# A change to a kernel

A Trainium2 kernel in Tile. Each change is traced through the code before it is run; then its result is given, and at the end why.

## The inputs

From the reference program:

~~~python
D_MODEL = 1024
BATCH = 1
SEQ = 256
DEPTH = 2
CTX_LEN = 256
GRID_W = 64
MLA_HEADS = 8
MLA_NOPE = 64
MLA_ROPE = 32
MLA_V = 64
MLA_QK = MLA_NOPE + MLA_ROPE
Q_LORA = 768
KV_LORA = 256
NA_HEADS = 8
NA_DIM = 64
NA_KH = 8
NA_KW = 16
D_FF = 4 * D_MODEL
N_BRANCH = 2
ROPE_BASE = 10000.0
ROPE_PAIRS = MLA_ROPE // 4
EPS = 1e-6
Q_BLOCK = 128
OFF_CQ = N_BRANCH * D_MODEL
OFF_CKV = OFF_CQ + Q_LORA
OFF_KR = OFF_CKV + KV_LORA
OFF_NA = OFF_KR + MLA_ROPE
IN_COLS = OFF_NA + 3 * NA_HEADS * NA_DIM
kernel_name = "hybrid_mla_natten_dit_trunk"
_drawn_inputs = setup_inputs
def setup_inputs(seed: int = 0) -> dict:
    key = jax.random.key(seed)
    ks = jax.random.split(key, 24)
    L = DEPTH
    gain = lambda k, n: 1.0 + _normal(k, (L, n), 0.1)
    return {
        "x": _normal(ks[0], (BATCH, SEQ, D_MODEL), 1.0),
        "c": _normal(ks[1], (BATCH, D_MODEL), 1.0),
        "ctx": _normal(ks[2], (BATCH, CTX_LEN, D_MODEL), 1.0),
        "c_ctx": _normal(ks[3], (D_MODEL,), 1.0),
        "w_ada": _normal(ks[4], (L, D_MODEL, 6 * D_MODEL), D_MODEL ** -0.5),
        "b_ada": _normal(ks[5], (L, 6 * D_MODEL), 0.02),
        "g_attn": gain(ks[6], D_MODEL),
        "w_in": _normal(ks[7], (L, D_MODEL, IN_COLS), D_MODEL ** -0.5),
        "g_qa": gain(ks[8], Q_LORA),
        "w_uq": _normal(ks[9], (L, Q_LORA, MLA_HEADS * MLA_QK), Q_LORA ** -0.5),
        "g_kva": gain(ks[10], KV_LORA),
        "w_ukv": _normal(ks[11], (L, KV_LORA, MLA_HEADS * (MLA_NOPE + MLA_V)), KV_LORA ** -0.5),
        "g_mla_q": gain(ks[12], MLA_QK),
        "g_mla_k": gain(ks[13], MLA_QK),
        "g_na_q": gain(ks[14], NA_DIM),
        "g_na_k": gain(ks[15], NA_DIM),
        "rpb": _normal(ks[16], (L, NA_HEADS, 2 * NA_KH - 1, 2 * NA_KW - 1), 0.1),
        "w_mla_o": _normal(ks[17], (L, MLA_HEADS * MLA_V, D_MODEL), (MLA_HEADS * MLA_V) ** -0.5),
        "w_na_o": _normal(ks[18], (L, NA_HEADS * NA_DIM, D_MODEL), (NA_HEADS * NA_DIM) ** -0.5),
        "w_out": _normal(ks[19], (L, D_MODEL, D_MODEL), D_MODEL ** -0.5),
        "g_mlp": gain(ks[20], D_MODEL),
        "w_ff1": _normal(ks[21], (L, D_MODEL, D_FF), D_MODEL ** -0.5),
        "w_ff2": _normal(ks[22], (L, D_FF, D_MODEL), D_FF ** -0.5),
    }
def setup_inputs(seed=0):
    import zlib
    import numpy as np
    out = dict(_drawn_inputs(seed))
    spreads = {}
    factors = {'g_attn': 3.37,
     'g_qa': 8.0,
     'g_kva': 3.461,
     'g_mla_q': 8.0,
     'g_mla_k': 8.0,
     'g_na_q': 8.0,
     'g_na_k': 8.0,
     'rpb': 8.0}
    for name, (base, spread) in spreads.items():
        noise = np.random.default_rng([zlib.crc32(name.encode()), seed]).standard_normal(out[name].shape)
        drawn = base * np.exp(spread * noise) if base else spread * noise
        out[name] = __import__('jax').numpy.asarray(drawn.astype(out[name].dtype))
    for name, factor in factors.items():
        out[name] = (out[name] * factor).astype(out[name].dtype)
    return out
~~~

## The kernel

This version passes the check below.

~~~python
from contextlib import ExitStack
import concourse.bass as bass
import concourse.tile as tile
from concourse import mybir
from concourse._compat import with_exitstack
F32 = mybir.dt.float32
F32R = mybir.dt.float32r
AF = mybir.ActivationFunctionType
ALU = mybir.AluOpType
AX = mybir.AxisListType.X
D = 1024
KD = 8
DEPTH = 2
LC = 256
LX = 256
TT = LC + LX
GW = 64
ROWS = LX // GW
NH = 8
NOPE = 64
RD = 32
HD = 64
QK = NOPE + RD
QL = 768
KVL = 256
DFF = 4096
OFF_CQ = 2 * D
OFF_CKV = OFF_CQ + QL
OFF_KR = OFF_CKV + KVL
OFF_NA = OFF_KR + RD
RW = 31
RPB = 15 * RW
EPS = 1e-6
NRAW, NHL, NTMP = 5, 3, 5
NG0 = 6
NSP = (3, 3, 3)
QSC = float(QK) ** -0.5
NSC = float(HD) ** -0.5
@with_exitstack
def trunk(ctx: ExitStack, tc, t):
    nc = tc.nc
    PSUM = bass.MemoryType.PSUM
    const = ctx.enter_context(tc.tile_pool(name="const", bufs=1))
    wp = ctx.enter_context(tc.tile_pool(name="w", bufs=1))
    act = ctx.enter_context(tc.tile_pool(name="act", bufs=1))
    sp = ctx.enter_context(tc.tile_pool(name="sp", bufs=1))
    pp = ctx.enter_context(tc.tile_pool(name="pp", bufs=1, space=PSUM))
    BANKS = {"A": 3, "B": 2, "C": 2, "D": 1}
    def ps(tag):
        return pp.tile([128, 512], F32, tag="ps" + tag, name="ps" + tag, bufs=BANKS[tag])
    cyc = [0]
    def psx():
        cyc[0] += 1
        return ps("ABACBAC"[cyc[0] % 7])
    ident = const.tile([128, 128], F32, name="ident")
    nc.sync.dma_start(out=ident, in_=t["ident"])
    rev = const.tile([128, 128], F32, name="rev")
    wmask = const.tile([128, GW], F32, name="wmask")
    ropec = const.tile([128, 2, 2, RD], F32, name="ropec")
    ropeq = const.tile([128, DEPTH, 2, 2, RD], F32, name="ropeq")
    gqr = const.tile([128, DEPTH, RD], F32, name="gqr")
    gkr = const.tile([128, DEPTH, RD], F32, name="gkr")
    gcm = const.tile([QK, DEPTH], F32, name="gcm")
    gcn = const.tile([128, DEPTH], F32, name="gcn")
    def bc(ap2d):
        return bass.AP(tensor=ap2d.tensor, offset=ap2d.offset, ap=[[0, 128]] + list(ap2d.ap))
    ones = const.tile([128, 3], F32, name="ones")
    nc.vector.memset(ones[:, 0:1], 1.0 / D)
    nc.vector.memset(ones[:, 1:2], 1.0 / QL)
    nc.vector.memset(ones[:, 2:3], 1.0 / KVL)
    mhalf = const.tile([128, 1], F32, name="mhalf")
    nc.vector.memset(mhalf, -0.5)
    NPR = 48 + 8 + 8 + 6 + 2
    prow = [const.tile([NPR, 128], F32, name=f"prow{l}") for l in range(DEPTH)]
    crow = const.tile([16, 128], F32, name="crow")
    pT = const.tile([128, DEPTH, NPR], F32, name="pT")
    cT = const.tile([128, 16], F32, name="cT")
    xT_d = tc.dram_tile([128, KD, TT], F32, name="xT_d")
    g_d = tc.dram_tile([128, 16, TT], F32, name="g_d")
    def mm3(out, sh, sl, mh, ml, first, last):
        nc.tensor.matmul(out, sh, mh, start=first, stop=False)
        nc.tensor.matmul(out, sh, ml, start=False, stop=False)
        nc.tensor.matmul(out, sl, mh, start=False, stop=last)
    def raw_tile():
        return wp.tile([128, 1024], F32, tag="raw", name="raw", bufs=NRAW)
    def hl_tile():
        hi = wp.tile([128, 1024], F32R, tag="whi", name="whi", bufs=NHL)
        lo = wp.tile([128, 1024], F32R, tag="wlo", name="wlo", bufs=NHL)
        return hi, lo
    def v3(tl, k, n):
        return tl[:, : k * n].rearrange("p (k n) -> p k n", k=k)
    def wraw(w, k0, kc, c0, cols, alt=None):
        raw = v3(alt() if alt else raw_tile(), kc, cols)
        nc.sync.dma_start(
            out=raw,
            in_=w[k0 * 128:(k0 + kc) * 128, c0:c0 + cols].rearrange("(k p) f -> p k f", p=128),
        )
        return raw
    def wsplit(src, k, n):
        hi, lo = hl_tile()
        hi, lo = v3(hi, k, n), v3(lo, k, n)
        nc.scalar.activation(out=hi, in_=src, func=AF.Copy)
        nc.vector.tensor_tensor(out=lo, in0=src, in1=hi.bitcast(F32), op=ALU.subtract)
        return hi, lo
    def proj_a(w, k0, kc, f0, nf, moves, cols, evac, bank=None):
        mh, ml = moves
        N = cols.stop - cols.start
        per = 8 // kc
        for f in range(0, nf, per):
            raw = wraw(w, k0, kc, (f0 + f) * 128, per * 128)
            h, lo = wsplit(raw, kc, per * 128)
            for j in range(per):
                fs = slice(j * 128, (j + 1) * 128)
                o = (ps(bank[(f + j) % len(bank)]) if bank else psx())[:, :N]
                for k in range(kc):
                    mm3(o, h[:, k, fs], lo[:, k, fs], mh(k)[:, cols], ml(k)[:, cols], k == 0, k == kc - 1)
                evac(f + j, o)
                flush()
                if tick[0]:
                    ntick[0] += 1
                    if ntick[0] % tick[0] == 0 and len(fill) > keep[0]:
                        filler(1, "BC"[ntick[0] // tick[0] % 2])
    tick, ntick, keep = [0], [0], [0]
    def rsqrt(dst, src):
        n = 1
        for d in src.shape[1:]:
            n *= d
        e = mhalf[:, 0:1].to_broadcast([128, n])
        return nc.gpsimd.tensor_tensor(out=dst, in0=src, in1=e, op=ALU.pow)
    silu = const.tile([128, KD, 32], F32, name="silu")
    modT = [const.tile([128, 48, 2], F32, name=f"modT{l}") for l in range(DEPTH)]
    A1 = [const.tile([128, KD, 2], F32, name=f"A1_{l}") for l in range(DEPTH)]
    A2 = [const.tile([128, KD, 2], F32, name=f"A2_{l}") for l in range(DEPTH)]
    G1 = [const.tile([128, KD, 2], F32, name=f"G1_{l}") for l in range(DEPTH)]
    def ada_unit(l, j, f, bank="C", alt=None, defer=False):
        c0 = j * 8 + f
        o = ps(bank)
        for r in range(2):
            raw = wraw(t["w_ada"][l], r * 4, 4, c0 * 128, 256, alt)
            for g in range(4):
                k = r * 4 + g
                nc.tensor.matmul(
                    o[32 * g:32 * g + 32, :256], silu[:, k], raw[:, g],
                    start=(r == 0), stop=(r == 1),
                    tile_position=(0, 32 * g),
                )
        s = sp.tile([128, 256], F32, tag="ada", name="ada", bufs=2)
        nc.scalar.activation(out=s, in_=o[:, :256], func=AF.Copy)
        def second():
            o2 = ps(bank)
            for b in range(2):
                nc.tensor.transpose(o2[:, b * 128:(b + 1) * 128], s[:, b * 128:(b + 1) * 128], ident)
            m = modT[l][:, c0:c0 + 2, :]
            nc.vector.tensor_reduce(
                out=m, in_=o2[:, :256].rearrange("p (b g z) -> p b z g", b=2, g=4)[:, :, 0:2, :],
                op=ALU.add, axis=AX,
            )
            nc.vector.tensor_tensor(
                out=m, in0=m, in1=pT[:, l, c0:c0 + 2].unsqueeze(2).to_broadcast([128, 2, 2]), op=ALU.add)
            if j in (1, 4):
                go = 48 if j == 1 else 56
                A = (A1 if j == 1 else A2)[l]
                nc.vector.scalar_tensor_tensor(
                    out=A[:, f:f + 2, :], in0=m, scalar=1.0,
                    in1=pT[:, l, go + f:go + f + 2].unsqueeze(2).to_broadcast([128, 2, 2]),
                    op0=ALU.add, op1=ALU.mult)
            if j == 2:
                nc.vector.tensor_scalar(out=G1[l][:, f:f + 2, :], in0=m, scalar1=0.5, scalar2=None, op0=ALU.mult)
        if not defer:
            return second()
        ada_late.append(second)
    ada_late = []
    def r_tok(acc, T, col):
        nt = T // 128
        o = ps("D")
        for i in range(nt):
            nc.tensor.matmul(o[:, i:i + 1], acc[:, i * 128:(i + 1) * 128], ones[:, col:col + 1],
                             start=True, stop=True)
        ms = sp.tile([128, 4], F32, tag="ms", name="ms", bufs=2)
        nc.vector.tensor_scalar(out=ms[:, :nt], in0=o[:, :nt], scalar1=EPS, scalar2=None, op0=ALU.add)
        r = sp.tile([128, 4], F32, tag="rt", name="rt", bufs=4)
        rsqrt(r[:, :nt], ms[:, :nt])
        return r
    def r_bcast(r, T):
        o = ps("D")
        for i in range(T // 128):
            nc.tensor.matmul(o[:, i * 128:(i + 1) * 128], r[:, i:i + 1].to_broadcast([128, 128]), ident,
                             start=True, stop=True)
        return o
    def sumsq(xT, T):
        acc = sp.tile([128, TT], F32, tag="acc", name="acc", bufs=2)
        for k in range(KD):
            sq = sp.tile([128, TT], F32, tag="tmp", name="sq", bufs=NTMP)
            if k == 0:
                nc.scalar.activation(out=acc[:, :T], in_=xT[:, k, :], func=AF.Square)
            else:
                nc.scalar.activation(out=sq[:, :T], in_=xT[:, k, :], func=AF.Square)
                nc.vector.tensor_tensor(out=acc[:, :T], in0=acc[:, :T], in1=sq[:, :T], op=ALU.add)
        return acc
    def norm_apply(k, xT, R, A, SH, hh, hl, streams):
        T = streams[-1][1].stop
        u = sp.tile([128, TT], F32, tag="tmp", name="u", bufs=NTMP)
        for s, c in streams:
            nc.vector.scalar_tensor_tensor(out=u[:, c], in0=xT[:, k, c], scalar=A[:, k, s:s + 1],
                                           in1=R[:, c], op0=ALU.mult, op1=ALU.mult)
        for s, c in streams:
            nc.scalar.activation(out=hh[:, k, c], in_=u[:, c], func=AF.Identity, bias=SH[:, k, s:s + 1])
        for s, c in streams:
            nc.vector.scalar_tensor_tensor(out=hl[:, k, c], in0=u[:, c], scalar=SH[:, k, s:s + 1],
                                           in1=hh[:, k, c].bitcast(F32), op0=ALU.add, op1=ALU.subtract)
    def atile(tag, T=TT, dt=F32R, n=8):
        a = act.tile([128, 4096], dt, tag=tag, name=tag, bufs=2 if tag in "hG" else 1)
        return a[:, :n * T].rearrange("p (k n) -> p k n", k=n)
    def load_rows(l, eng):
        o = 0
        for src, n in ((t["b_ada"][l], 48), (t["g_attn"][l], 8), (t["g_mlp"][l], 8), (t["g_qa"][l], 6),
                       (t["g_kva"][l], 2)):
            eng.dma_start(out=prow[l][o:o + n, :], in_=src.rearrange("(r q) -> r q", q=128))
            o += n
    def rows_t(l):
        o = ps("D")
        nc.tensor.transpose(o[:, :NPR], prow[l], ident[:NPR, :NPR])
        nc.vector.tensor_copy(pT[:, l, :], o[:, :NPR])
    warm = const.tile([128, 1], F32, name="warm")
    nc.scalar.activation(out=warm, in_=mhalf, func=AF.Exp)
    nc.sync.dma_start(out=crow[0:8, :], in_=t["c"][0].rearrange("(r q) -> r q", q=128))
    nc.sync.dma_start(out=crow[8:16, :], in_=t["c_ctx"].rearrange("(r q) -> r q", q=128))
    pre_ctx = ExitStack()
    xpool = pre_ctx.enter_context(tc.tile_pool(name="pre", bufs=1))
    xT = xpool.tile([128, KD, TT], F32, name="xT")
    gcm2 = xpool.tile([NOPE, DEPTH], F32, name="gcm2")
    gcn2 = xpool.tile([128, DEPTH], F32, name="gcn2")
    xrow = act.tile([128, 4096], F32, tag="G", name="xrow", bufs=2).rearrange("p (i d) -> p i d", i=4)
    for i in range(4):
        src = t["ctx"] if i < 2 else t["x"]
        nc.gpsimd.dma_start(out=xrow[:, i], in_=src[0, (i % 2) * 128:(i % 2 + 1) * 128, :])
    load_rows(0, nc.scalar)
    o = ps("D")
    nc.tensor.transpose(o[:, :16], crow, ident[:16, :16])
    nc.vector.tensor_copy(cT, o[:, :16])
    nc.vector.memset(silu, 0.0)
    e = const.tile([128, 16], F32, name="e")
    nc.scalar.activation(out=e, in_=cT, func=AF.Exp, scale=-1.0)
    nc.vector.tensor_scalar(out=e, in0=e, scalar1=1.0, scalar2=None, op0=ALU.add)
    nc.vector.reciprocal(out=e, in_=e)
    for z in range(2):
        cs = slice(8 - 8 * z, 16 - 8 * z)
        nc.vector.tensor_tensor(out=silu[:, :, z], in0=cT[:, cs], in1=e[:, cs], op=ALU.mult)
    rows_t(0)
    def late_consts():
        dma = nc.gpsimd.dma_start
        dma(out=gqr, in_=bc(t["g_mla_q"][:, NOPE:QK]))
        dma(out=gkr, in_=bc(t["g_mla_k"][:, NOPE:QK]))
        dma(out=ropec, in_=t["rope"])
        dma(out=gcm[0:NOPE, :], in_=t["g_mla_q"][:, 0:NOPE].rearrange("l d -> d l"))
        dma(out=gcm2, in_=t["g_mla_k"][:, 0:NOPE].rearrange("l d -> d l"))
        for z in (0, HD):
            dma(out=gcn[z:z + HD, :], in_=t["g_na_q"].rearrange("l d -> d l"))
            dma(out=gcn2[z:z + HD, :], in_=t["g_na_k"].rearrange("l d -> d l"))
        dma(out=rev, in_=t["rev"])
        dma(out=wmask, in_=t["wmask"])
        load_rows(1, nc.gpsimd)
        keep, v = tc.keep_in_program_order, nc.vector
        keep(v.memset(gcm[NOPE:QK, :], 1.0))
        keep(v.tensor_scalar(out=gqr, in0=gqr, scalar1=QSC, scalar2=None, op0=ALU.mult))
        keep(v.scalar_tensor_tensor(out=gcm[0:NOPE], in0=gcm[0:NOPE], scalar=QSC, in1=gcm2, op0=ALU.mult, op1=ALU.mult))
        keep(v.scalar_tensor_tensor(out=gcn, in0=gcn, scalar=NSC, in1=gcn2, op0=ALU.mult, op1=ALU.mult))
        for l in range(DEPTH):
            keep(v.tensor_tensor(out=ropeq[:, l].rearrange("p a b d -> p (a b) d"),
                                 in0=ropec.rearrange("p a b d -> p (a b) d"),
                                 in1=gqr[:, l, :].unsqueeze(1).to_broadcast([128, 4, RD]), op=ALU.mult))
    ss0 = const.tile([128, 4], F32, name="ss0")
    for i in range(4):
        junk = xpool.tile([128, D], F32, tag="junk", name="junk", bufs=1)
        nc.scalar.activation(out=junk, in_=xrow[:, i], func=AF.Square, accum_out=ss0[:, i:i + 1])
    nc.vector.tensor_scalar(out=ss0, in0=ss0, scalar1=1.0 / D, scalar2=EPS, op0=ALU.mult, op1=ALU.add)
    r0 = sp.tile([128, 4], F32, tag="rt", name="rt", bufs=4)
    r0_ins = rsqrt(r0, ss0)
    R0p = r_bcast(r0, TT)
    R0 = sp.tile([128, TT], F32, tag="acc", name="R0", bufs=2)
    nc.scalar.activation(out=R0, in_=R0p, func=AF.Copy)
    def load_xT(k):
        o = ps("CD"[k % 2])
        for i in range(4):
            nc.tensor.transpose(o[:, i * 128:(i + 1) * 128], xrow[:, i, k * 128:(k + 1) * 128], ident)
        if k % 2:
            nc.vector.tensor_copy(xT[:, k, :], o)
        else:
            nc.scalar.activation(out=xT[:, k, :], in_=o, func=AF.Copy)
    spare = act.tile([128, 6144], F32, tag="M", name="spare", bufs=1).rearrange("p (i n) -> p i n", i=6)
    nalt = [0]
    def alt():
        nalt[0] += 1
        return spare[:, nalt[0] % 6]
    both = [(0, slice(0, LC)), (1, slice(LC, TT))]
    fill = []
    def filler(n, bank="C"):
        flush()
        for _ in range(min(n, len(fill))):
            ada_unit(*fill.pop(0), bank, None, True)
    def spare_fill(n):
        n = min(n, len(fill))
        if n:
            sp_ = act.tile([128, 6144], F32, tag="M", name="spare", bufs=1).rearrange("p (i n) -> p i n", i=6)
            left = list(range(6))
            for _ in range(n):
                ada_unit(*fill.pop(0), "C", lambda: sp_[:, left.pop(0)])
    def flush():
        while ada_late:
            ada_late.pop(0)()
    for l in range(DEPTH):
        last = l == DEPTH - 1
        c_lat = slice(LC, TT)
        c_all = slice(0, TT)
        c_q = c_lat if last else c_all
        TQ = c_q.stop - c_q.start
        q0 = c_q.start // 128
        nq = TQ // 128
        w_in = t["w_in"][l]
        SH1, SH2, GT2 = modT[l][:, 0:8, :], modT[l][:, 24:32, :], modT[l][:, 40:48, :]
        if l == 0:
            R = R0
        else:
            acc = sumsq(xT, TT)
            R = r_bcast(r_tok(acc, TT, 0), TT)
            spare_fill(NSP[2])
        hh, hl = atile("h"), atile("h")
        cqp = [ps("A"), ps("A"), ps("A"), ps("B"), ps("B"), ps("C") if l else ps("C")]
        for kk in range(0, KD, 2):
            def ada2(k):
                if l == 0 and k < KD:
                    ada_unit(0, 1, k, "C", alt)
                    ada_unit(0, 0, k, "D", alt)
            if kk == 0:
                ada2(0)
            raws = [wraw(w_in, k, 1, OFF_CQ, QL) for k in (kk, kk + 1)]
            if l == 0 and kk == 0:
                for k in range(KD):
                    load_xT(k)
            ada2(kk + 2)
            for k, raw in zip((kk, kk + 1), raws):
                norm_apply(k, xT, R, A1[l], SH1, hh, hl, both)
                wh, wl = wsplit(raw, 1, QL)
                for f in range(6):
                    fs = slice(f * 128, (f + 1) * 128)
                    mm3(cqp[f][:, :TQ], wh[:, 0, fs], wl[:, 0, fs], hh[:, k, c_q], hl[:, k, c_q],
                        k == 0, k == KD - 1)
        if l == 0:
            fill += [(0, j, f) for j in (2, 4, 3, 5) for f in range(0, 8, 2)]
            fill += [(1, j, f) for j in (1, 0, 2, 4, 3, 5) for f in range(0, 8, 2)]
        if l == 0:
            with tc.issue_after(r0_ins.ins):
                late_consts()
        nc.sync.dma_start(out=xT_d, in_=xT)
        pre_ctx.close()
        ap_ctx = ExitStack()
        ap = ap_ctx.enter_context(tc.tile_pool(name=f"attn{l}", bufs=1))
        ch, cl = atile("G"), atile("G")
        def lat_evac(f, g, src, cols, acc, first):
            n = cols.stop - cols.start
            sq = acc if first else sp.tile([128, TT], F32, tag="tmp", name="sq", bufs=NTMP)
            nc.scalar.activation(out=sq[:, :n], in_=src, func=AF.Square)
            if not first:
                nc.vector.tensor_tensor(out=acc[:, :n], in0=acc[:, :n], in1=sq[:, :n], op=ALU.add)
            nc.scalar.activation(out=ch[:, f, cols], in_=src, func=AF.Copy, scale=g)
            nc.vector.scalar_tensor_tensor(out=cl[:, f, cols], in0=src, scalar=g,
                                           in1=ch[:, f, cols].bitcast(F32), op0=ALU.mult, op1=ALU.subtract)
        acck = sp.tile([128, TT], F32, tag="acc", name="acck", bufs=2)
        def ckv_evac(f, o):
            lat_evac(6 + f, pT[:, l, 70 + f:71 + f], o, c_all, acck, f == 0)
        mqk = act.tile([128, 6144], F32, tag="M", name="mqk", bufs=1)
        mqk = mqk.rearrange("p (t h d) -> p t h d", t=8, h=NH)
        mq, mk = mqk[:, 0:4], mqk[:, 4:8]
        mv = ap.tile([128, 4, NH, HD], F32, tag="v", name="mv", bufs=1)
        kr = ap.tile([128, 4, RD], F32, tag="kr", name="kr", bufs=1)
        krs = ap.tile([128, 4], F32, tag="krs", name="krs", bufs=1)
        def proj_b(load, nk, act_h, act_l, toks, N, evac):
            tiles = [load(i) for i in range(nk)]
            total = sum(len(x[2]) for x in tiles)
            for p0 in range(0, len(toks), 2):
                pair = toks[p0:p0 + 2]
                outs = [ps("A")[:, :N] for _ in pair]
                n = 0
                for wh, wl, ks in tiles:
                    for j, k in enumerate(ks):
                        for o, tk in zip(outs, pair):
                            cs = slice(tk * 128, (tk + 1) * 128)
                            mm3(o, act_h(k)[:, cs], act_l(k)[:, cs], wh[:, j], wl[:, j], n == 0, n == total - 1)
                        n += 1
                for o, tk in zip(outs, pair):
                    evac(tk, o)
        H = lambda k: hh[:, k]
        Lo = lambda k: hl[:, k]
        def loader(w, k0, c0, W, kper, kc):
            def f(i):
                raw = wraw(w, k0 + i * kper, kper, c0, W)
                h, lo = wsplit(raw, kper, W)
                return h, lo, list(range(i * kper, (i + 1) * kper))
            return f
        def small(tag, n=8, bufs=4):
            return sp.tile([128, n], F32, tag=tag, name=tag, bufs=bufs)
        def sqt():
            return sp.tile([128, TT], F32, tag="tmp", name="sq", bufs=NTMP)
        def head_ss(dst, src, n, dim, scale=1.0):
            sq = sqt()[:, :n * dim].rearrange("p (h d) -> p h d", h=n)
            nc.scalar.activation(out=sq, in_=src, func=AF.Square, scale=scale)
            nc.vector.tensor_reduce(out=dst, in_=sq, op=ALU.add, axis=AX)
        def fin_r(dst, ss, dim):
            nc.gpsimd.tensor_scalar(out=ss, in0=ss, scalar1=1.0 / dim, scalar2=EPS, op0=ALU.mult, op1=ALU.add)
            rsqrt(dst, ss)
        def hstat(name):
            return ap.tile([128, 4, NH], F32, name=name)
        def rope(z, tab, lt, n):
            a = sp.tile([128, 256], F32, tag="ro", name="ro", bufs=2)[:, :n * RD].rearrange("p (h d) -> p h d", h=n)
            b = sp.tile([128, 256], F32, tag="ro", name="ro", bufs=2)[:, :n * RD].rearrange("p (h d) -> p h d", h=n)
            cs = tab[:, lt, 0, :].unsqueeze(1).to_broadcast([128, n, RD])
            sn = tab[:, lt, 1, :].unsqueeze(1).to_broadcast([128, n, RD])
            nc.gpsimd.tensor_tensor(out=a, in0=z, in1=cs, op=ALU.mult)
            nc.gpsimd.tensor_tensor(out=b, in0=z, in1=sn, op=ALU.mult)
            for half in range(2):
                zz = z[:, :, half * 16:(half + 1) * 16]
                aa = a[:, :, half * 16:(half + 1) * 16]
                bb = b[:, :, half * 16:(half + 1) * 16]
                nc.gpsimd.tensor_tensor(out=zz[:, :, 0:8], in0=aa[:, :, 0:8], in1=bb[:, :, 8:16], op=ALU.add)
                nc.gpsimd.tensor_tensor(out=zz[:, :, 8:16], in0=aa[:, :, 8:16], in1=bb[:, :, 0:8], op=ALU.add)
        def kr_evac(o):
            z = sp.tile([128, TT], F32, tag="tmp", name="krT", bufs=NTMP)
            nc.scalar.activation(out=z[:RD, :], in_=o[:RD, :], func=AF.Copy)
            o2 = ps("D")
            for tk in range(4):
                nc.tensor.transpose(o2[:, tk * RD:(tk + 1) * RD], z[:RD, tk * 128:(tk + 1) * 128], ident[:RD, :RD])
            o2 = o2[:, :4 * RD].rearrange("p (t d) -> p t d", t=4)
            sq = sqt()[:, :4 * RD].rearrange("p (t d) -> p t d", t=4)
            nc.scalar.activation(out=sq, in_=o2, func=AF.Square)
            nc.vector.tensor_reduce(out=krs, in_=sq, op=ALU.add, axis=AX)
            nc.vector.tensor_tensor(out=kr, in0=o2, in1=gkr[:, l, :].unsqueeze(1).to_broadcast([128, 4, RD]),
                                    op=ALU.mult)
            for lt in range(2):
                rope(kr[:, 2 + lt:3 + lt, :], ropec, lt, 1)
        proj_a(w_in, 0, KD, OFF_CKV // 128, 3, (H, Lo), c_all, lambda f, o: ckv_evac(f, o) if f < 2 else kr_evac(o),
               "CDC")
        accq = sp.tile([128, TT], F32, tag="acc", name="accq", bufs=2)
        for f in range(6):
            lat_evac(f, pT[:, l, 64 + f:65 + f], cqp[f][:, :TQ], c_q, accq, f == 0)
        rq = r_tok(accq, TQ, 1)
        rk = r_tok(acck, TT, 2)
        def gate_evac(f, o):
            g = sp.tile([128, TT], F32, tag="tmp", name="g", bufs=NTMP)
            nc.scalar.activation(out=g[:, :TQ], in_=o, func=AF.Tanh, scale=0.5)
            nc.scalar.dma_start(out=g_d[:, f, :TQ], in_=g[:, :TQ])
        ngate = [0]
        def gates(n, bank="A"):
            for _ in range(n):
                f = ngate[0]
                proj_a(w_in, 0, KD, f, 1, (H, Lo), c_q, lambda _, o: gate_evac(f, o), bank)
                ngate[0] += 1
                if l == 0:
                    filler(1, "A")
        qrs, krr, krz = hstat("qrs"), hstat("krr"), hstat("krz")
        def q_stat(tk):
            fin_r(qrs[:, tk, :], qrs[:, tk, :], QK)
            nc.gpsimd.tensor_scalar(out=qrs[:, tk, :], in0=qrs[:, tk, :], scalar1=rq[:, tk - q0:tk - q0 + 1],
                                    scalar2=0.0, op0=ALU.mult, op1=ALU.add)
        def q_fin(tk):
            z = mq[:, tk, :, NOPE:QK]
            if tk >= 2:
                rope(z, ropeq[:, l], tk - 2, NH)
            else:
                nc.gpsimd.tensor_tensor(out=z, in0=z, in1=gqr[:, l, :].unsqueeze(1).to_broadcast([128, NH, RD]),
                                        op=ALU.mult)
        def k_stat(tk):
            ss = krr[:, tk, :]
            nc.gpsimd.tensor_scalar(out=ss, in0=ss, scalar1=krs[:, tk:tk + 1], scalar2=0.0, op0=ALU.add, op1=ALU.add)
            fin_r(krr[:, tk, :], ss, QK)
            nc.gpsimd.tensor_scalar(out=krz[:, tk, :], in0=krr[:, tk, :], scalar1=rk[:, tk:tk + 1], scalar2=0.0,
                                    op0=ALU.mult, op1=ALU.add)
        for h0, n in ((0, 3), (3, 3), (6, 2)):
            def evac(tk, o):
                dst = mq[:, tk, h0:h0 + n, :]
                nc.scalar.activation(out=dst, in_=o.rearrange("p (h d) -> p h d", h=n), func=AF.Copy)
                head_ss(qrs[:, tk, h0:h0 + n], dst, n, QK, rq[:, tk - q0:tk - q0 + 1])
                if h0 == 6:
                    q_stat(tk)
            proj_b(loader(t["w_uq"][l], 0, h0 * QK, n * QK, 3, 2), 2, lambda k: ch[:, k], lambda k: cl[:, k],
                   list(range(q0, 4)), n * QK, evac)
        for hf in range(2):
            def evac(tk, o):
                hs = slice(hf * 4, (hf + 1) * 4)
                src = o.rearrange("p (h d) -> p h d", h=4)
                rs = rk[:, tk:tk + 1]
                dst = mk[:, tk, hs, 0:NOPE]
                nc.vector.tensor_copy(dst, src[:, :, 0:NOPE])
                nc.scalar.activation(out=mv[:, tk, hs, :], in_=src[:, :, NOPE:128], func=AF.Copy, scale=rs)
                head_ss(krr[:, tk, hs], dst, 4, NOPE, rs)
                if hf == 1:
                    k_stat(tk)
            proj_b(loader(t["w_ukv"][l], 0, hf * 512, 512, 2, 1), 1, lambda k: ch[:, 6 + k], lambda k: cl[:, 6 + k],
                   [0, 1, 2, 3], 512, evac)
        def k_fin(tk):
            z = mk[:, tk, :, 0:NOPE]
            nc.gpsimd.tensor_tensor(out=z, in0=z, in1=krz[:, tk, :].unsqueeze(2).to_broadcast([128, NH, NOPE]),
                                    op=ALU.mult)
            nc.gpsimd.tensor_tensor(out=mk[:, tk, :, NOPE:QK], in0=kr[:, tk, :].unsqueeze(1).to_broadcast([128, NH, RD]),
                                    in1=krr[:, tk, :].unsqueeze(2).to_broadcast([128, NH, RD]), op=ALU.mult)
        for tk in range(4):
            k_fin(tk)
        for tk in range(q0, 4):
            q_fin(tk)
        gates(NG0, "B")
        def qk_tile():
            return ap.tile([128, 512], F32R, tag="qk", name="qk", bufs=8)
        def split_ps(hi, lo, src, g=None):
            if g is None:
                nc.scalar.activation(out=hi, in_=src, func=AF.Copy)
                nc.vector.tensor_tensor(out=lo, in0=src, in1=hi.bitcast(F32), op=ALU.subtract)
            else:
                nc.scalar.activation(out=hi, in_=src, func=AF.Copy, scale=g)
                nc.vector.scalar_tensor_tensor(out=lo, in0=src, scalar=g, in1=hi.bitcast(F32),
                                               op0=ALU.mult, op1=ALU.subtract)
        def prep_mla(h):
            o = ps("C")
            for tk in range(q0, 4):
                nc.tensor.transpose(o[:QK, tk * 128:(tk + 1) * 128], mq[:, tk, h, :], ident)
            qh, ql = qk_tile(), qk_tile()
            split_ps(qh[:QK, c_q], ql[:QK, c_q], o[:QK, c_q], gcm[:, l:l + 1])
            o = ps("C")
            for tk in range(4):
                nc.tensor.transpose(o[:QK, tk * 128:(tk + 1) * 128], mk[:, tk, h, :], ident)
            kh, kl = qk_tile(), qk_tile()
            split_ps(kh[:QK, :], kl[:QK, :], o[:QK, :])
            return qh, ql, kh, kl, h
        def score_mla(o, p, tk, K):
            qh, ql, kh, kl, _ = p
            cs = slice(tk * 128, (tk + 1) * 128)
            mm3(o, qh[:QK, cs], ql[:QK, cs], kh[:QK, :K], kl[:QK, :K], True, True)
        na_pair = {}
        def prep_na(h):
            if h % 2 == 0:
                cs = slice(h * HD, (h + 2) * HD)
                o = ps("C")
                for tk in range(q0, 4):
                    nc.tensor.transpose(o[:, tk * 128:(tk + 1) * 128], nqk[:, tk, cs], rev if tk >= 2 else ident)
                qh, ql = qk_tile(), qk_tile()
                split_ps(qh[:, c_q], ql[:, c_q], o[:, c_q], gcn[:, l:l + 1])
                o = ps("C")
                for tk in range(4):
                    nc.tensor.transpose(o[:, tk * 128:(tk + 1) * 128], nqk[:, 4 + tk, cs], ident)
                kh, kl = qk_tile(), qk_tile()
                split_ps(kh, kl, o)
                na_pair[0] = (qh, ql, kh, kl)
            bias = ap.tile([128, 2, ROWS, GW], F32, tag="bias", name="bias", bufs=2)
            for row in range(ROWS):
                src = bass.AP(tensor=t["rpb"].tensor, offset=(l * NH + h) * RPB + (7 - row) * RW + 15 - (GW - 1),
                              ap=[[1, GW], [RW, ROWS], [1, GW]])
                pr = (row % 2) * 64
                nc.sync.dma_start(out=bias[pr:pr + 64, row // 2], in_=src)
            nc.gpsimd.tensor_tensor(out=bias.rearrange("p a i j -> p (a i) j"), in0=bias.rearrange("p a i j -> p (a i) j"),
                                    in1=wmask.unsqueeze(1).to_broadcast([128, 2 * ROWS, GW]), op=ALU.add)
            return na_pair[0] + (bias, (h % 2) * HD)
        def score_na(o, p, tk, K):
            qh, ql, kh, kl, bias, z = p
            cs = slice(tk * 128, (tk + 1) * 128)
            zs = slice(z, z + HD)
            mm3(o, qh[zs, cs], ql[zs, cs], kh[zs, :K], kl[zs, :K], True, True)
            if tk >= 2:
                b = bias[:, tk - 2].rearrange("p i j -> p (i j)")
                nc.vector.tensor_tensor(out=o[:, LC:TT], in0=o[:, LC:TT], in1=b, op=ALU.add)
        def soft(p, score, toks, K, perm):
            P = []
            for tk in toks:
                o = ps("B")[:, :K]
                score(o, p, tk, K)
                nm = small("nm", 1)
                nc.vector.tensor_reduce(out=nm, in_=o, op=ALU.max, axis=AX, negate=True)
                pt = ap.tile([128, TT], F32, tag="P", name="P", bufs=4)
                s = small("sm", 1)
                sc = 1.0
                if score is score_mla:
                    sc = qrs[:, tk, p[4]:p[4] + 1]
                    nm2 = small("nm2", 1)
                    nc.vector.tensor_tensor(out=nm2, in0=nm, in1=sc, op=ALU.mult)
                    nm = nm2
                nc.scalar.activation(out=pt[:, :K], in_=o, func=AF.Exp, bias=nm, scale=sc, accum_out=s)
                ri = small("ri", 1)
                nc.vector.reciprocal(out=ri, in_=s)
                nc.vector.tensor_scalar(out=pt[:, :K], in0=pt[:, :K], scalar1=ri, scalar2=None, op0=ALU.mult)
                P.append(pt)
            out = []
            for kp in range(K // 256):
                o = ps("C")
                for kt in range(2):
                    for i, pt in enumerate(P):
                        nc.tensor.transpose(o[:, kt * 256 + i * 128:kt * 256 + (i + 1) * 128],
                                            pt[:, (kp * 2 + kt) * 128:(kp * 2 + kt + 1) * 128], perm if K == TT else ident)
                pT_ = ap.tile([128, 2, 256], F32, tag="PT", name="PT", bufs=4)
                if kp == 0:
                    nc.scalar.activation(out=pT_, in_=o.rearrange("p (a n) -> p a n", a=2), func=AF.Copy)
                else:
                    nc.vector.tensor_copy(pT_, o.rearrange("p (a n) -> p a n", a=2))
                out.append(pT_)
            return out
        def attend(prep, score, vsel, ev, perm):
            groups = ([] if last else [([0, 1], LC, 0)]) + [([2, 3], TT, 1)]
            nxt = prep(0)
            for hp in range(NH // 2):
                pa = nxt
                pb = prep(2 * hp + 1)
                yo = ps("D")
                for gi, (toks, K, st) in enumerate(groups):
                    ta = soft(pa, score, toks, K, perm)
                    if gi == len(groups) - 1 and hp < NH // 2 - 1:
                        nxt = prep(2 * hp + 2)
                    tb = soft(pb, score, toks, K, perm)
                    oc = slice(st * 256, (st + 1) * 256)
                    nkt = K // 128
                    for kt in range(nkt):
                        def av(z, tr):
                            return nc.tensor.matmul(
                                yo[z * 64:(z + 1) * 64, oc], vsel(kt, 2 * hp + z), tr[kt // 2][:, kt % 2, :],
                                start=kt == 0, stop=kt == nkt - 1, tile_position=(0, z * 64))
                        first = av(1, tb)
                        with tc.issue_after(first.ins):
                            av(0, ta)
                ev(hp, yo[:, c_q])
        yv = act.tile([128, 4096], F32, tag="G", name="yv", bufs=2)
        y1 = yv[:, :2048].rearrange("p (k n) -> p k n", k=4)
        nv = yv[:, 2048:].rearrange("p (t n) -> p t n", t=4)
        def ev_y1(hp, o):
            nc.scalar.activation(out=y1[:, hp, c_q], in_=o, func=AF.Copy)
        attend(prep_mla, score_mla, lambda kt, h: mv[:, kt, h, :], ev_y1, ident)
        nqk = act.tile([128, 4096], F32, tag="G", name="nqk", bufs=2).rearrange("p (t n) -> p t n", t=8)
        nrs = ap.tile([128, 8, NH], F32, name="nrs")
        def chunk_na(part, half, toks):
            def evac(tk, o):
                cs = slice(half * 256, (half + 1) * 256)
                if part == 2:
                    nc.scalar.activation(out=nv[:, tk, cs], in_=o, func=AF.Copy)
                    return
                i = 4 * part + tk
                nc.scalar.activation(out=nqk[:, i, cs], in_=o, func=AF.Copy)
                head_ss(nrs[:, i, half * 4:half * 4 + 4], nqk[:, i, cs].rearrange("p (h d) -> p h d", h=4), 4, HD)
                if half == 1:
                    fin_r(nrs[:, i, :], nrs[:, i, :], HD)
                    z = nqk[:, i, :].rearrange("p (h d) -> p h d", h=NH)
                    nc.gpsimd.tensor_tensor(out=z, in0=z, in1=nrs[:, i, :].unsqueeze(2).to_broadcast([128, NH, HD]),
                                            op=ALU.mult)
            proj_b(loader(w_in, 0, OFF_NA + part * 512 + half * 256, 256, 4, 8), 2, H, Lo, toks, 256, evac)
        for part in (1, 0, 2):
            for half in range(2):
                chunk_na(part, half, list(range(q0, 4)) if part == 0 else [0, 1, 2, 3])
        ym = act.tile([128, 6144], F32R, tag="M", name="ym", bufs=1).rearrange("p (z k n) -> p z k n", z=3, k=4)
        nc.scalar.activation(out=ym[:, 2, :, c_q], in_=y1[:, :, c_q], func=AF.Copy)
        def ev_y2(hp, o):
            nc.scalar.activation(out=ym[:, 0, hp, c_q], in_=o, func=AF.Copy)
            nc.vector.tensor_tensor(out=ym[:, 1, hp, c_q], in0=o, in1=ym[:, 0, hp, c_q].bitcast(F32), op=ALU.subtract)
        attend(prep_na, score_na, lambda kt, h: nv[:, kt, h * HD:(h + 1) * HD], ev_y2, rev)
        gates(16 - ngate[0])
        ap_ctx.close()
        po_ctx = ExitStack()
        po = po_ctx.enter_context(tc.tile_pool(name=f"post{l}", bufs=1))
        xT = po.tile([128, KD, TQ], F32, name="xT")
        nc.scalar.dma_start(out=xT, in_=xT_d[:, :, c_q])
        gh, gl = atile("h", TQ), atile("h", TQ)
        y1l = po.tile([128, 4096], F32R, tag="fl", name="y1l", bufs=1)[:, :2048].rearrange("p (k n) -> p k n", k=4)
        for k in range(4):
            nc.vector.tensor_tensor(out=y1l[:, k, c_q], in0=y1[:, k, c_q], in1=ym[:, 2, k, c_q].bitcast(F32),
                                    op=ALU.subtract)
        wa, wb = t["w_mla_o"][l], t["w_na_o"][l]
        ys = ((lambda k: ym[:, 2, k, c_q], lambda k: y1l[:, k, c_q]), (lambda k: ym[:, 0, k, c_q], lambda k: ym[:, 1, k, c_q]))
        for f in range(0, 8, 2):
            wab = [wsplit(wraw(w_, 0, 4, f * 128, 256), 4, 256) for w_ in (wa, wb)]
            for j in range(2):
                zs = [None, None]
                fs = slice(j * 128, (j + 1) * 128)
                g2 = po.tile([128, 2, TT], F32, tag="g2", name="g2", bufs=2)
                nc.scalar.dma_start(out=g2[:, :, :TQ], in_=g_d[:, f + j:f + j + 9:8, :TQ])
                for b in (1, 0):
                    (h, lo), (yh, yl) = wab[b], ys[b]
                    o = psx()[:, :TQ]
                    for k in range(4):
                        mm3(o, h[:, k, fs], lo[:, k, fs], yh(k), yl(k), k == 0, k == 3)
                    zs[b] = o
                for b in range(2):
                    nc.vector.scalar_tensor_tensor(out=g2[:, b, :TQ], in0=g2[:, b, :TQ], scalar=1.0, in1=zs[b],
                                                   op0=ALU.add, op1=ALU.mult)
                m = sp.tile([128, TT], F32, tag="tmp", name="m", bufs=NTMP)
                nc.gpsimd.tensor_tensor(out=m[:, :TQ], in0=g2[:, 0, :TQ], in1=g2[:, 1, :TQ], op=ALU.add)
                nc.scalar.activation(out=gh[:, f + j, :], in_=m[:, :TQ], func=AF.Copy)
                nc.gpsimd.tensor_tensor(out=gl[:, f + j, :], in0=m[:, :TQ], in1=gh[:, f + j, :].bitcast(F32),
                                        op=ALU.subtract)
        streams = [(1, slice(0, LX))] if last else both
        loc = slice(0, TQ)
        def res_add(gate):
            def f_(f, o):
                for s, c in streams:
                    nc.vector.scalar_tensor_tensor(out=xT[:, f, c], in0=o[:, c], scalar=gate[:, f, s:s + 1],
                                                   in1=xT[:, f, c], op0=ALU.mult, op1=ALU.add)
            return f_
        proj_a(t["w_out"][l], 0, KD, 0, 8, (lambda k: gh[:, k], lambda k: gl[:, k]), loc, res_add(G1[l]))
        acc = sumsq(xT, TQ)
        R = r_bcast(r_tok(acc, TQ, 0), TQ)
        if l == 0:
            rows_t(1)
        spare_fill(NSP[l])
        mh, ml = atile("G", TQ), atile("G", TQ)
        for k in range(KD):
            norm_apply(k, xT, R, A2[l], SH2, mh, ml, streams)
        def ff1(g):
            if g % 2 == 1:
                ah, al = atile("h", TQ), atile("h", TQ)
            else:
                ah = act.tile([128, 4096], F32R, tag="M", name="fa", bufs=1)[:, :8 * TQ].rearrange("p (k n) -> p k n", k=8)
                al = po.tile([128, 4096], F32R, tag="fl", name="fl", bufs=1)[:, :8 * TQ].rearrange("p (k n) -> p k n", k=8)
            def ev(f, o):
                r = sp.tile([128, TT], F32, tag="tmp", name="r", bufs=NTMP)
                nc.scalar.activation(out=r[:, :TQ], in_=o, func=AF.Relu)
                s = sp.tile([128, TT], F32, tag="tmp", name="s", bufs=NTMP)
                nc.vector.tensor_tensor(out=s[:, :TQ], in0=r[:, :TQ], in1=r[:, :TQ], op=ALU.mult)
                nc.scalar.activation(out=ah[:, f, :], in_=s[:, :TQ], func=AF.Copy)
                nc.gpsimd.tensor_tensor(out=al[:, f, :], in0=s[:, :TQ], in1=ah[:, f, :].bitcast(F32), op=ALU.subtract)
            proj_a(t["w_ff1"][l], 0, KD, g * 8, 8, (lambda k: mh[:, k], lambda k: ml[:, k]), loc, ev)
            return ah, al
        if last:
            xo = [po.tile([128, D], F32, tag="xo", name="xo", bufs=2) for _ in range(2)]
        def emit_out(f):
            o = ps("C")
            for i in range(2):
                nc.tensor.transpose(o[:, i * 128:(i + 1) * 128], xT[:, f, i * 128:(i + 1) * 128], ident)
            for i in range(2):
                nc.vector.tensor_copy(xo[i][:, f * 128:(f + 1) * 128], o[:, i * 128:(i + 1) * 128])
                if f % 4 == 3:
                    cs = slice((f - 3) * 128, (f + 1) * 128)
                    (nc.sync, nc.scalar)[i].dma_start(out=t["out"][0, i * 128:(i + 1) * 128, cs], in_=xo[i][:, cs])
        def ff2(g, a):
            add = res_add(GT2)
            def ev(f, o):
                add(f, o)
                if last and g == 3 and f:
                    emit_out(f - 1)
            proj_a(t["w_ff2"][l], g * 8, 8, 0, 8, (lambda k: a[0][:, k], lambda k: a[1][:, k]), loc, ev)
            if last and g == 3:
                emit_out(KD - 1)
        tick[0], keep[0] = (2, NSP[1] + NSP[2]) if l == 0 else (0, 0)
        prev = ff1(0)
        for g in range(1, 4):
            cur = ff1(g)
            ff2(g - 1, prev)
            prev = cur
        ff2(3, prev)
        flush()
        tick[0] = 0
        pre_ctx = po_ctx
    po_ctx.close()
_INS = ["x", "c", "ctx", "c_ctx", "w_ada", "b_ada", "g_attn", "w_in", "g_qa", "w_uq", "g_kva", "w_ukv",
        "g_mla_q", "g_mla_k", "g_na_q", "g_na_k", "rpb", "w_mla_o", "w_na_o", "w_out", "g_mlp", "w_ff1", "w_ff2"]
def _consts():
    import numpy as np
    pairs = RD // 4
    inv = (np.float32(10000.0) ** (-np.arange(pairs, dtype=np.float32) / np.float32(pairs))).astype(np.float32)
    tok = np.arange(LX)
    ar = (tok // GW).astype(np.float32)[:, None] * inv
    ac = (tok % GW).astype(np.float32)[:, None] * inv
    cr, sr, cc, sc = (f(a).astype(np.float32) for a in (ar, ac) for f in (np.cos, np.sin))
    C = np.concatenate([cr, cr, cc, cc], 1)
    S = np.concatenate([sr, -sr, sc, -sc], 1)
    rope = np.stack([C, S], 1).reshape(2, 128, 2, RD).transpose(1, 0, 2, 3)
    col = np.arange(GW)
    st = np.clip(col - 8, 0, GW - 16)
    ok = (col[None, :] >= st[:, None]) & (col[None, :] < st[:, None] + 16)
    m = np.where(ok, np.float32(0), np.float32(-1e30)).astype(np.float32)[::-1]
    z = np.zeros((GW, GW), np.float32)
    j = np.eye(GW, dtype=np.float32)[::-1]
    return {
        "ident": np.eye(128, dtype=np.float32),
        "rev": np.ascontiguousarray(np.block([[j, z], [z, j]]), np.float32),
        "rope": np.ascontiguousarray(rope, np.float32),
        "wmask": np.ascontiguousarray(np.concatenate([m, m], 0)),
    }
def kernel(**inputs):
    import numpy as _np
    import concourse.bacc as _bacc
    import concourse.tile as _tile
    from concourse import mybir as _mybir
    from concourse.bass_utils import run_bass_kernel_spmd as _run
    nc = _bacc.Bacc("TRN2", target_bir_lowering=False, num_devices=1)
    arrays, t = {}, {}
    src = {n: _np.ascontiguousarray(inputs[n]) for n in _INS}
    src.update(_consts())
    for name, a in src.items():
        arrays[f"in_{name}_dram"] = a
        t[name] = nc.dram_tensor(f"in_{name}_dram", a.shape, _mybir.dt.from_np(a.dtype), kind="ExternalInput").ap()
    t["out"] = nc.dram_tensor("out_0_dram", (1, LX, D), F32, kind="ExternalOutput").ap()
    with _tile.TileContext(nc) as tc:
        trunk(tc, t)
    r = _run(nc, [arrays], core_ids=[0])
    return r.results[0]["out_0_dram"]
~~~

## The check

Each version is built for the chip and then run in the instruction-level simulator with its race detector on. The run must end, and the outputs must be finite and agree with the reference within bounds. A version can fail by a data race, a semaphore race, a deadlock, NaN or inf, wrong values, a read of memory that it has not written, or a refusal by the build. The simulator fills memory that was never written with NaN and refuses most reads of bytes that still belong to an earlier tile. Tile gives a tile its slot at its first write; tiles of one tag take their slots in the order in which the code first writes them, while other ready work may be reordered; a deadlock over slots is found when the kernel is built.

## Change 1, to the kernel above

~~~diff
--- before.py
+++ after.py
@@ -298,13 +298,21 @@
         flush()
         for _ in range(min(n, len(fill))):
             ada_unit(*fill.pop(0), bank, None, True)
-    def spare_fill(n):
+    def rms_x(xT, T, n):
         n = min(n, len(fill))
+        left = list(range(6))
         if n:
             sp_ = act.tile([128, 6144], F32, tag="M", name="spare", bufs=1).rearrange("p (i n) -> p i n", i=6)
-            left = list(range(6))
-            for _ in range(n):
+        def unit():
+            if len(left) > 6 - 2 * n:
                 ada_unit(*fill.pop(0), "C", lambda: sp_[:, left.pop(0)])
+        acc = sumsq(xT, T)
+        unit()
+        r = r_tok(acc, T, 0)
+        unit()
+        R = r_bcast(r, T)
+        unit()
+        return R
     def flush():
         while ada_late:
             ada_late.pop(0)()
@@ -321,9 +329,7 @@
         if l == 0:
             R = R0
         else:
-            acc = sumsq(xT, TT)
-            R = r_bcast(r_tok(acc, TT, 0), TT)
-            spare_fill(NSP[2])
+            R = rms_x(xT, TT, NSP[2])
         hh, hl = atile("h"), atile("h")
         cqp = [ps("A"), ps("A"), ps("A"), ps("B"), ps("B"), ps("C") if l else ps("C")]
         for kk in range(0, KD, 2):
@@ -426,6 +432,10 @@
         def kr_evac(o):
             z = sp.tile([128, TT], F32, tag="tmp", name="krT", bufs=NTMP)
             nc.scalar.activation(out=z[:RD, :], in_=o[:RD, :], func=AF.Copy)
+            krT.append(z)
+        krT = []
+        def kr_tok():
+            z = krT[0]
             o2 = ps("D")
             for tk in range(4):
                 nc.tensor.transpose(o2[:, tk * RD:(tk + 1) * RD], z[:RD, tk * 128:(tk + 1) * 128], ident[:RD, :RD])
@@ -483,6 +493,8 @@
                     q_stat(tk)
             proj_b(loader(t["w_uq"][l], 0, h0 * QK, n * QK, 3, 2), 2, lambda k: ch[:, k], lambda k: cl[:, k],
                    list(range(q0, 4)), n * QK, evac)
+            if h0 == 0:
+                kr_tok()
         for hf in range(2):
             def evac(tk, o):
                 hs = slice(hf * 4, (hf + 1) * 4)
@@ -659,7 +671,6 @@
         po_ctx = ExitStack()
         po = po_ctx.enter_context(tc.tile_pool(name=f"post{l}", bufs=1))
         xT = po.tile([128, KD, TQ], F32, name="xT")
-        nc.scalar.dma_start(out=xT, in_=xT_d[:, :, c_q])
         gh, gl = atile("h", TQ), atile("h", TQ)
         y1l = po.tile([128, 4096], F32R, tag="fl", name="y1l", bufs=1)[:, :2048].rearrange("p (k n) -> p k n", k=4)
         for k in range(4):
@@ -668,6 +679,8 @@
         wa, wb = t["w_mla_o"][l], t["w_na_o"][l]
         ys = ((lambda k: ym[:, 2, k, c_q], lambda k: y1l[:, k, c_q]), (lambda k: ym[:, 0, k, c_q], lambda k: ym[:, 1, k, c_q]))
         for f in range(0, 8, 2):
+            if f == 4:
+                nc.scalar.dma_start(out=xT, in_=xT_d[:, :, c_q])
             wab = [wsplit(wraw(w_, 0, 4, f * 128, 256), 4, 256) for w_ in (wa, wb)]
             for j in range(2):
                 zs = [None, None]
@@ -697,11 +710,9 @@
                                                    in1=xT[:, f, c], op0=ALU.mult, op1=ALU.add)
             return f_
         proj_a(t["w_out"][l], 0, KD, 0, 8, (lambda k: gh[:, k], lambda k: gl[:, k]), loc, res_add(G1[l]))
-        acc = sumsq(xT, TQ)
-        R = r_bcast(r_tok(acc, TQ, 0), TQ)
+        R = rms_x(xT, TQ, NSP[l])
         if l == 0:
             rows_t(1)
-        spare_fill(NSP[l])
         mh, ml = atile("G", TQ), atile("G", TQ)
         for k in range(KD):
             norm_apply(k, xT, R, A2[l], SH2, mh, ml, streams)
~~~

### Trace

1. The hunks, in order.
 - `spare_fill` becomes `rms_x(xT, T, n)`: `sumsq`, `r_tok`, `r_bcast` with a `unit()` after each. Touches tag "M" (`sp_`), PSUM "C" and "D", tags "acc", "tmp", "ms", "rt", "ada", list `fill`, and `modT`/`A1`/`A2`/`G1`/`pT` through `ada_unit`.
 - Head of layer 1: `R = rms_x(xT, TT, NSP[2])`.
 - `kr_evac` keeps only the copy to `z` (tag "tmp") and appends it to `krT`; the rest becomes `kr_tok` (PSUM "D", `krs`, `kr`).
 - `kr_tok()` is called after the first `w_uq` chunk (`h0 == 0`).
 - The load of `xT` from `xT_d` moves from the start of the post phase to `f == 4` of the output projection loop.
 - After `w_out`: `R = rms_x(xT, TQ, NSP[l])`, then `if l == 0: rows_t(1)`; the old `spare_fill(NSP[l])`, which came after `rows_t(1)`, is gone.

2. Count of units in `rms_x`. With n = 3 the test is `len(left) > 6 - 2 * n`, that is, above 0. `left` has 6 entries, and each `ada_unit` calls `alt` twice (r = 0, 1). Lengths at the three tests are 6, 4, 2, so three units run and use slices 0 to 5 once each. `sp_` is bound whenever n is nonzero; with n = 0 the test is 6 > 6 and no unit runs. The count equals the old one.

3. Which entries of `fill` are popped? Layer 0 appends 4 × 4 = 16 entries for layer 0 (j = 2, 4, 3, 5), then 6 × 4 = 24 for layer 1. In layer 0, `gates(NG0, "B")` and `gates(16 - ngate[0])` run 16 gates, each with `filler(1, "A")`: 16 pops, exactly the layer-0 entries. `tick[0]` is 0 until the feed-forward, so nothing else pops. At the post-phase `rms_x` of layer 0 the head of the list is (1,1,0), (1,1,2), (1,1,4). The feed-forward then cuts 21 to `keep` = 6, three for the head of layer 1 and three for its post phase. The counts agree with `NSP`.

4. What do those three units read? `defer` is False, so `return second()` runs at once. For (1,1,0), c0 = 8, and `second` issues `in1=pT[:, l, c0:c0 + 2]`, which is `pT[:, 1, 8:10]`; since j = 1 it then reads `pT[:, 1, 48:50]` into `A1[1]`. The middle unit reads columns 10:12 and 50:52, the last 12:14 and 52:54.

5. Who writes `pT[:, 1, :]`? The only writer of `pT` is `rows_t`, in `nc.vector.tensor_copy(pT[:, l, :], o[:, :NPR])`. `rows_t(0)` is called in the preamble and fills index 0. `rows_t(1)` is called once, in the post phase of layer 0. `load_rows(1, nc.gpsimd)` fills `prow[1]`, not `pT`. There is no memset of `pT`.

6. Order after the change: `R = rms_x(xT, TQ, NSP[l])` emits all three units, and only the following line is `if l == 0: rows_t(1)`. Before the change, `rows_t(1)` stood ahead of `spare_fill(NSP[l])`, so the units had a written source. Could the scheduler still run the write first? Dependencies come from the order in which the code issues accesses. A read traced before the write gives the write a write-after-read edge on it: `rows_t(1)`'s copy must wait for the three reads. Reordering is thus forbidden in exactly the direction that would save it. The reads take bytes of `pT[:, 1]` nothing has written. `pT` has its slot from `rows_t(0)`, and the "const" pool is never closed or reused, so no older data lies there. This is certain on every schedule.

7. Consequence, if the read goes through: `modT[1][:, 8:10]` becomes 'sum + unwritten bytes', and `A1[1]` follows. No later write repairs them, since each (l, j, f) is popped once. Layer 1 would scale its attention input with them. The first event is the read itself.

8. The other call of `rms_x`, at the head of layer 1: its units are (1,3,4), (1,3,6), (1,5,0), after `rows_t(1)`, so `pT[:, 1]` is written by then. `A1[1]` and `SH1` were meant to be filled during the layer-0 post phase. The post phase of layer 1 pops (1,5,2), (1,5,4), (1,5,6), before `GT2` is read in `ff2`. No ordering fault here beyond step 6.

9. `krT` held longer: after its write come the `sq` tiles of `lat_evac` for f = 1..5 and up to four from `head_ss`, nine tiles of tag "tmp" with five slots. Would the fifth wait on `z`, which waits on `kr_tok`, whose "D" tile is first written after `r_tok(accq)`? That would be a cycle under strict rotation. But slots come from a free pool, as the passing code itself requires: `cqp[5]` holds one of two "C" banks while `ada2(4)` takes two further "C" tiles in turn. So four "tmp" slots circulate; each `sq` is released by its own add or reduce, and `z` keeps its slot. No cycle.

10. `kr_tok` against its readers: `krs` is first read by `k_stat` in the `hf` loop and `kr` by `k_fin`, both after `h0 == 0`. `krT = []` is bound before `proj_a` calls `kr_evac`, and it is fresh in every layer. The operands (PSUM from a transpose, read by ScalarE and VectorE, then GpSimd on SBUF `kr`) are the earlier ones; GpSimd touches no PSUM, which the Trainium skill forbids on its PSUM page.

11. The moved `xT` load: the first reader is `res_add` in the `w_out` projection, after the loop. It is issued at `f == 4`, one of the trips 0, 2, 4, 6, so exactly once. `xT_d` was written whole earlier in the layer. Tile orders load and reader. Closed.

12. PSUM "D" in `rms_x`: `r_tok`'s tile is released by its `ms` op, then `r_bcast` takes the bank until `norm_apply`. `rows_t(1)` waits for it, and `norm_apply` of layer 0 needs `A2[0]` and `SH2` of layer 0 only, so nothing circles. The units use "C" only.

13. Weighing: the holds, counts and moved load close. The one fault is the read of `pT[:, 1, 8:14]` and `pT[:, 1, 48:54]` ahead of their only writer, certain on every schedule. NaN downstream would be its effect only if the read went through, so the forecast is a failure by reading memory that was never written, with NaN as the neighbouring description.

Verdict before the run: it reads memory that it has not written, or goes out of bounds (chance of passing: 3 in 100).

### Result

The version read memory that it had not written, or went out of bounds.

~~~text
RuntimeError: Attempt to read data for sbuf tensor pT_89 (id: 20) accessed memory that's uninitialized
~~~

## Trying a fix

Steps 5 and 6 found it: the message's `pT_89` is the tile `pT`, read by the three units of `rms_x` before `rows_t(1)` fills `pT[:, 1]`. The repair must trace that writer before the call; step 8 clears the other call.

~~~diff
--- before.py
+++ after.py
@@ -711,7 +711,7 @@
             return f_
         proj_a(t["w_out"][l], 0, KD, 0, 8, (lambda k: gh[:, k], lambda k: gl[:, k]), loc, res_add(G1[l]))
-        R = rms_x(xT, TQ, NSP[l])
         if l == 0:
             rows_t(1)
+        R = rms_x(xT, TQ, NSP[l])
         mh, ml = atile("G", TQ), atile("G", TQ)
         for k in range(KD):
~~~

The copy into `pT[:, 1, :]` is now traced before every read by the units, so each read waits for it. `prow[1]` was loaded in `late_consts`. The single "D" bank goes from `rows_t(1)` to `r_tok` to `r_bcast`, and no earlier holder needs a later one, so no cycle arises. The remaining risk is that the early stop hid a fault in the held `krT` or the late `xT` load; steps 9 to 11 argue against one. Chance of passing: 92 in 100.

The patched version passed the check.

The pass confirms that the read of unwritten `pT` is gone and that no second fault the check can see lay behind it; the patched version was not run on a chip. Two statements swap, which cures the fault and keeps all of the change. `rows_t(1)` merely takes the "D" bank before `r_tok`. The try says that the writer must be traced before the call. By the order of accesses it need only come after `late_consts()` and before the first `unit()`; no other place was run. The held `krT` and the late `xT` load were not tested alone.

## Why change 1 failed

By the check's statement, bytes must be written before they are read. Tile draws the order between a write and a read from the order in which the code issues them. In the kernel before change 1, `rows_t(1)` stood between `r_bcast` and `spare_fill(NSP[l])`, which protected the units.

A chip would be harmed too: leftover bytes would enter `modT[1]` and `A1[1]`, which scales layer 1's attention input (not run).

The trace in hindsight. The forecast was right, and by the real cause. Steps 5 and 6 decided it.

Step 6 is false in one count: it says the copy "must wait for the three reads". Three units with j = 1 read `pT[:, 1]` twice each, so there are six reads; the order drawn from them stands.

The recounts of steps 2 to 4 and 8 hold: lengths 6, 4, 2; 16 pops; 21 cut to 6; heads (1,3,4) and (1,5,2).

Step 9 argues free-pool slots from the passing code. The failing run reached the simulator, and the patched version passed with `krT` held as long, so no cycle over those slots arose. Its pass also bears out the conclusions of steps 10 and 11. For step 12 the patch changed the order on "D": the failing run, which got through the build, shows that the old order has no deadlock over slots, and the pass shows the same of the new one.

To carry over. When a change moves work ahead of statements that it used to follow, list the bytes that the work reads, per layer index. If a statement it has jumped over writes any of them, the read gets what stood there before that write: an older value, or memory that was never written.
